# A change to a kernel

A Trainium2 kernel in raw Bass for eight cores. Each change is traced through the code before it is run; then its result is given, and at the end why.

## The inputs

From the reference program:

~~~python
D_MODEL = 2048
BATCH = 8
SEQ = 2048
DEPTH = 1
HEAD_DIM = 128
N_HEADS_A = 8
N_HEADS_B = 8
D_A = N_HEADS_A * HEAD_DIM
D_B = N_HEADS_B * HEAD_DIM
D_MIX = D_A + D_B
IDX_HEADS = 16
IDX_DIM = 64
DSA_TOPK_MAX = 256
MOBA_BLOCK = 256
MOBA_TOPK_MAX = 3
DSA_Q_CHUNK = 64
MOBA_Q_CHUNK = 16
RMS_EPS = 1e-6
NEG_INF = -1e30
COL_WIDTHS = [D_A, D_A, D_A, D_A,
              IDX_HEADS * IDX_DIM, IDX_DIM, IDX_HEADS,
              D_B, D_B, D_B, D_B]
D_IN = sum(COL_WIDTHS)
COL_SPLITS = [int(s) for s in np.cumsum(COL_WIDTHS)[:-1]]
def setup_inputs(seed: int = 0) -> dict:
    key = jax.random.key(seed)
    ks = jax.random.split(key, 12)
    nrm = jax.random.normal
    x = nrm(ks[0], (BATCH, SEQ, D_MODEL), jnp.float32)
    c = nrm(ks[1], (BATCH, D_MODEL), jnp.float32)
    w_ada = nrm(ks[2], (DEPTH, D_MODEL, 3 * D_MODEL), jnp.float32) * (0.5 * D_MODEL ** -0.5)
    b_ada = 0.01 * nrm(ks[3], (DEPTH, 3 * D_MODEL), jnp.float32)
    g_norm = 1.0 + 0.02 * nrm(ks[4], (DEPTH, D_MODEL), jnp.float32)
    w_in = nrm(ks[5], (DEPTH, D_MODEL, D_IN), jnp.float32) * D_MODEL ** -0.5
    q_norm_a = 1.0 + 0.02 * nrm(ks[6], (DEPTH, HEAD_DIM), jnp.float32)
    k_norm_a = 1.0 + 0.02 * nrm(ks[7], (DEPTH, HEAD_DIM), jnp.float32)
    k_norm_idx = 1.0 + 0.02 * nrm(ks[8], (DEPTH, IDX_DIM), jnp.float32)
    q_norm_b = 1.0 + 0.02 * nrm(ks[9], (DEPTH, HEAD_DIM), jnp.float32)
    k_norm_b = 1.0 + 0.02 * nrm(ks[10], (DEPTH, HEAD_DIM), jnp.float32)
    w_out = nrm(ks[11], (DEPTH, D_MIX, D_MODEL), jnp.float32) * D_MIX ** -0.5
    return {"x": x, "c": c, "w_ada": w_ada, "b_ada": b_ada, "g_norm": g_norm, "w_in": w_in,
            "q_norm_a": q_norm_a, "k_norm_a": k_norm_a, "k_norm_idx": k_norm_idx,
            "q_norm_b": q_norm_b, "k_norm_b": k_norm_b, "w_out": w_out}
~~~

## The kernel

This version passes the check below. Parts that the changes do not touch are left out, as marked.

~~~python
import numpy as np
import ml_dtypes
import concourse.bass as bass
import concourse.mybir as mybir
from contextlib import ExitStack
from concourse.bass_utils import run_bass_kernel_spmd
F32 = mybir.dt.float32
BF16 = mybir.dt.bfloat16
U8 = mybir.dt.uint8
AF = mybir.ActivationFunctionType
ALU = mybir.AluOpType
AX = mybir.AxisListType
L = 2048
D = 2048
NB = 16
DIN = 9296
NIT = 14
TOPK = 256
MASKV = -60000.0
EPS = 1e-6
NEG = -1.0e30
QB = ((0, 1024, 2048, 3072), (5200, 6224, 7248, 8272))
class Sem:
    def __init__(self, name, step=1):
        self.name = name
        self.step = step
        self.handle = None
        self.count = 0
        self.value = {}
    def up(self, *event):
        self.count += self.step
        self.value[event] = self.count
        return self.handle, self.step
    def at(self, *event):
        return self.handle, self.value.get(event, 1)
class Dry:
    def _op(self, *args, **kwargs):
        return self
    then_inc = wait_ge = matmul = transpose = activation = dma_start = memset = max = _op
    tensor_copy = tensor_tensor = tensor_scalar = scalar_tensor_tensor = tensor_reduce = reciprocal = affine_select = _op
def chunks(n, w=512):
    return [(c0, min(w, n - c0)) for c0 in range(0, n, w)]
def mtoff(i):
    return 2048 * i - 64 * i * (i - 1)
def build_nc():
    nc = bass.Bass("TRN2", target_bir_lowering=False)
    def dram(n, s, dt=F32, kind="ExternalInput"):
        return nc.dram_tensor(n, s, dt, kind=kind).ap()
    x_d = dram("x", [L, D])
    c2_d = dram("c2", [128, 16])
    wada_d = dram("w_ada", [D, 3 * D])
    bsh_d = dram("bsh", [128, 16])
    bsc_d = dram("bsc", [128, 16])
    bgate_d = dram("bgate", [1, D])
    g2_d = dram("g2", [128, 16])
    win_d = dram("w_in", [D, DIN])
    gains_d = dram("gains", [128, 5])
    wout_d = dram("w_out", [D, D])
    identf_d = dram("identf", [128, 128])
    pow2_d = dram("pow2", [128, 32])
    biasc_d = dram("biasc", [128, 152])
    cbf_d = dram("cbf", [128, 1664], BF16)
    out_d = dram("out", [L, D], kind="ExternalOutput")
    wada_v = wada_d.rearrange("(kh kl) n -> kl kh n", kl=128)
# ... lines 65 to 67 left out
    def sb(n, s, dt):
        return es.enter_context(nc.sbuf_tensor(n, s, dt))
    with es:
        hT_t = sb("hT", [128, 16 * 2048], BF16)
        R1 = sb("R1", [128, 33792], BF16)
        RP = sb("RP", [128, 8448], BF16)
# ... lines 74 to 77 left out
        RT = sb("RT", [128, 2560], BF16)
# ... lines 79 to 82 left out
        gatebc = sb("gatebc", [128, D], F32)
        identf = sb("identf_s", [128, 128], F32)
        cbf = sb("cbf_s", [128, 1664], BF16)
        pow2 = sb("pow2_s", [128, 32], F32)
        small = sb("small", [128, 640], F32)
        onesf = sb("onesf", [128, 128], F32)
        ksb = sb("ksb", [128, 8], BF16)[:, :]
        PS = [es.enter_context(nc.psum_tensor("ps%d" % i, [128, 512], F32))[:, :] for i in range(8)]
        hT = hT_t[:, :].rearrange("p (a t) -> p a t", a=16)
# ... lines 92 to 94 left out
        stgA = [R1[:, 8192 * i:8192 * (i + 1)].bitcast(F32).rearrange("p (a n) -> p a n", a=16) for i in range(2)]
        modrow = R1[:, 16384:16384 + 12288].bitcast(F32)
        bgrow = R1[0:1, 28672:28672 + 4096].bitcast(F32)
        xt = [RP[:, 0:4096].bitcast(F32), RP[:, 4096:8192].bitcast(F32)]
# ... lines 99 to 102 left out
        stg = [t[:, :].rearrange("p (a n) -> p a n", a=16) for t in stg_t]
# ... lines 104 to 108 left out
        junk = wvz_t[:, 0:2048]
# ... lines 110 to 128 left out
        sc = small[:, 0:16]
        Avec = small[:, 16:32]
        Shv = small[:, 32:48]
        bsh = small[:, 48:64]
        bsc = small[:, 64:80]
        g2 = small[:, 80:96]
        gains = small[:, 96:101]
        gq = small[:, 104:120]
        ss = small[:, 120:121]
        std = small[:, 121:122]
        rstd = small[:, 122:123]
# ... lines 140 to 142 left out
        c2 = small[:, 336:352]
        tmp16 = small[:, 352:368]
        epsc = small[:, 368:369]
        biasc = small[:, 400:552]
# ... lines 147 to 150 left out
        xos = [xt[0][:, i * 512:(i + 1) * 512] for i in range(4)]
        ots = [xt[1][:, i * 512:(i + 1) * 512] for i in range(4)]
        wob = hT
        d_const = Sem("d_const", 16)
        d_ada = [Sem("d_ada%d" % i, 16) for i in range(2)]
        d_x = [Sem("d_x%d" % i, 16) for i in range(2)]
        d_w = [Sem("d_w%d" % i, 16) for i in range(2)]
        d_xo = [Sem("d_xo%d" % i, 16) for i in range(4)]
        d_out = [Sem("d_out%d" % i, 16) for i in range(4)]
        t_mod = Sem("t_mod")
        t_x = Sem("t_x")
        t_proj = Sem("t_proj")
        t_nsum = Sem("t_nsum")
        t_lg = Sem("t_lg")
        t_score = Sem("t_score")
        t_mask = Sem("t_mask")
        t_gate = Sem("t_gate")
        t_s = Sem("t_s")
        t_pv = Sem("t_pv")
        t_out = Sem("t_out")
        a_mod = Sem("a_mod")
        a_x = Sem("a_x")
# ... lines 173 to 181 left out
        v_mod = Sem("v_mod")
        v_x = Sem("v_x")
        v_norm = Sem("v_norm")
        v_proj = Sem("v_proj")
        v_dg = Sem("v_dg")
        v_top = Sem("v_top")
        v_mask = Sem("v_mask")
        v_gate = Sem("v_gate")
        v_y = Sem("v_y")
        v_wo = Sem("v_wo")
        v_out = Sem("v_out")
        p_const = Sem("p_const")
# ... lines 194 to 196 left out
        p_wo = Sem("p_wo")
        sems = [d_const, *d_ada, *d_x, *d_w, *d_xo, *d_out, t_mod, t_x, t_proj, t_nsum, t_lg, t_score, t_mask, t_gate,
                t_s, t_pv, t_out, a_mod, a_x, a_sq, a_rs, a_proj, a_relu, a_score, a_mask, a_gate, a_exp, a_den,
                v_mod, v_x, v_norm, v_proj, v_dg, v_top, v_mask, v_gate, v_y, v_wo, v_out,
                p_const, p_cast, p_ki, p_top, p_wo]
        NSLAB = 9 + 64
        def slab(n):
            if n < 8:
                return 4096 + 128 * n, 128, [(wq, 0, 128, ("qi", n - 1, 3) if n else None)]
            if n == 8:
                return 5120, 80, [(wk[:, :, 0:64], 0, 64, None), (wk[:, :, 64:128], 0, 64, None), (wwi, 64, 80, None)]
            u, r = divmod(n - 9, 4)
            dst = (wq, wk, wv, wz)[r]
            last = (("q", u - 1, 3), ("k", u - 1, 3), ("v", u - 1, 3), ("z", u - 1, 3))[r] if u else None
            return QB[u // 8][r] + 128 * (u % 8), 128, [(dst, 0, 128, last)]
        def order_s(u):
            k = 0
            for j in range(4):
                for i in range(4 * j + 4):
                    yield j, i, (max(4 * j, i) - 4 * j) * 128, k
                    k += 1
        def sp(e):
            for dst, src in ((identf[:, :], identf_d), (cbf[:, :], cbf_d), (pow2[:, :], pow2_d), (biasc, biasc_d), (c2, c2_d),
                             (bsh, bsh_d), (bsc, bsc_d), (g2, g2_d), (gains, gains_d), (bgrow, bgate_d)):
                e.dma_start(out=dst, in_=src).then_inc(*d_const.up("all"))
            for ci in range(24):
                if ci >= 2:
                    e.wait_ge(*t_mod.at("ada", ci - 2))
                e.dma_start(out=stgA[ci % 2], in_=wada_v[:, :, ci * 256:(ci + 1) * 256]).then_inc(*d_ada[ci % 2].up(ci))
            for tb in range(NB):
                if tb >= 2:
                    e.wait_ge(*t_x.at(tb - 2, 3))
                e.dma_start(out=xt[tb % 2], in_=x_d[tb * 128:(tb + 1) * 128, :]).then_inc(*d_x[tb % 2].up(tb))
            for n in range(NSLAB):
                c0, ncol, casts = slab(n)
                if n >= 2:
                    e.wait_ge(*p_cast.at(n - 2))
                if n in (9, 10):
                    e.wait_ge(*v_mask.at(15))
                e.dma_start(out=stg[n % 2][:, :, 0:ncol], in_=win_v[:, :, c0:c0 + ncol]).then_inc(*d_w[n % 2].up(n))
            def wo_load(cc):
                if cc >= 2:
                    e.wait_ge(*p_wo.at(cc - 2, 14))
                    e.wait_ge(*v_wo.at(cc - 2, 15))
                else:
                    e.wait_ge(*p_cast.at(NSLAB - 2 + (cc + NSLAB) % 2))
                sl = (cc + NSLAB) % 2
                e.dma_start(out=stg[sl], in_=wout_v[:, :, cc * 128:(cc + 1) * 128]).then_inc(*d_w[sl].up("wo", cc))
            for cc in range(4):
                wo_load(cc)
            e.wait_ge(*t_pv.at(15, 39))
            e.wait_ge(*v_y.at(15, 3))
            nt = 0
            for dc in range(4):
                if dc < 3:
                    for cc in range(4 * dc + 4, 4 * dc + 8):
                        wo_load(cc)
                for tb in range(NB):
                    sl = nt % 4
                    if nt >= 4:
                        e.wait_ge(*v_out.at(nt - 4))
                    e.dma_start(out=xos[sl], in_=x_d[tb * 128:(tb + 1) * 128, dc * 512:(dc + 1) * 512]).then_inc(*d_xo[sl].up(nt))
                    e.wait_ge(*v_out.at(nt))
                    e.dma_start(out=out_d[tb * 128:(tb + 1) * 128, dc * 512:(dc + 1) * 512], in_=ots[sl]).then_inc(*d_out[sl].up(nt))
                    nt += 1
            for sl in range(4):
                e.wait_ge(*d_out[sl].at(60 + sl))
        def pool(e):
            e.memset(onesf[:, :], 1.0).then_inc(*p_const.up("ones"))
            e.memset(epsc, EPS).then_inc(*p_const.up("eps"))
            def cast(n):
                c0, ncol, casts = slab(n)
                e.wait_ge(*d_w[n % 2].at(n))
                for dst, s0, s1, last in casts:
                    if last is not None:
                        e.wait_ge(*t_proj.at(*last))
                    e.tensor_copy(out=dst, in_=stg[n % 2][:, :, s0:s1]).then_inc(*p_cast.up(n))
            e.wait_ge(*a_x.at(15))
            for n in range(9):
                cast(n)
            for tc in range(4):
                e.wait_ge(*v_norm.at("ki", tc))
            e.wait_ge(*t_proj.at("qi", 7, 3))
            e.tensor_copy(out=kiT_hi[64:128, :], in_=kiT[64:128, :]).then_inc(*p_ki.up("copy"))
            e.memset(kiT_hi[0:64, :], 0.0).then_inc(*p_ki.up("hi"))
            e.wait_ge(*p_ki.at("copy"))
            e.memset(kiT[64:128, :], 0.0).then_inc(*p_ki.up("lo"))
            for tb in range(NB):
                a = accs[tb % 4]
                e.wait_ge(*a_score.at(tb))
                if tb >= 2:
                    e.wait_ge(*v_top.at("range", tb))
                e.affine_select(out=a[:, tb * 128:(tb + 1) * 128], in_=a[:, tb * 128:(tb + 1) * 128], pattern=[[-1, 128]],
                                compare_op=ALU.is_ge, fill=NEG, base=0, channel_multiplier=1).then_inc(*p_top.up(tb))
            e.wait_ge(*v_mask.at(15))
            e.wait_ge(*t_mask.at(15, 3))
            e.wait_ge(*t_score.at(15, 3))
            e.memset(bmT, 0.0).then_inc(*p_const.up("bmT"))
            for n in range(9, NSLAB):
                cast(n)
            e.wait_ge(*t_proj.at("z", 15, 3))
            for cc in range(16):
                sl = (cc + NSLAB) % 2
                e.wait_ge(*d_w[sl].at("wo", cc))
                for mh in range(0, 16, 2):
                    e.tensor_tensor(out=wob[:, mh, cc * 128:(cc + 1) * 128], in0=stg[sl][:, mh, :],
                                    in1=gatebc[:, cc * 128:(cc + 1) * 128], op=ALU.mult).then_inc(*p_wo.up(cc, mh))
        def act(e):
            e.wait_ge(*d_const.at("all"))
            e.activation(out=sc, in_=c2, func=AF.Silu).then_inc(*a_mod.up("silu"))
            for q in range(4):
                e.wait_ge(*t_mod.at("gate", q))
                e.activation(out=gatebc[:, q * 512:(q + 1) * 512], in_=PS[3 + q % 2], func=AF.Identity).then_inc(*a_mod.up("gate", q))
            e.wait_ge(*v_mod.at("A"))
            for tb in range(NB):
                sl = tb % 2
                e.wait_ge(*d_x[sl].at(tb))
                e.activation(out=junk, in_=xt[sl], func=AF.Square, accum_out=ss).then_inc(*a_x.up("ss", tb))
                e.wait_ge(*a_x.at("ss", tb))
                if tb:
                    e.wait_ge(*v_x.at("rstd", tb - 1))
                e.activation(out=std, in_=ss, func=AF.Sqrt, bias=EPS, scale=1.0 / D).then_inc(*a_x.up("std", tb))
                for g in (0, 2):
                    e.wait_ge(*t_x.at(tb, g))
                    for qd in range(4):
                        dh = 4 * g + qd
                        e.activation(out=hT[:, dh, tb * 128:(tb + 1) * 128], in_=PS[g][:, qd * 128:(qd + 1) * 128], func=AF.Identity,
                                     bias=Shv[:, dh:dh + 1], scale=Avec[:, dh:dh + 1]).then_inc(*a_x.up(tb, g) if qd == 3 else a_x.up())
                if tb == 15:
                    a_x.value[(15,)] = a_x.value[(15, 2)]
            def rsqrt(n, pb, ndim, *event):
                e.wait_ge(*t_nsum.at(*event))
                if n is not None:
                    e.wait_ge(*v_norm.at(*n))
                e.activation(out=sd, in_=PS[pb], func=AF.Ln, bias=epsc, scale=1.0 / ndim).then_inc(*a_rs.up("ln", *event))
                e.wait_ge(*a_rs.at("ln", *event))
                e.activation(out=sd, in_=sd, func=AF.Exp, scale=-0.5).then_inc(*a_rs.up(*event))
# ... lines 334 to 372 left out
            for u in range(16):
# ... lines 374 to 397 left out
                for j, i, c0, k in order_s(u):
# ... lines 399 to 406 left out
                    if i == 4 * j + 3:
# ... lines 408 to 413 left out
                        e.wait_ge(*a_den.at("ln", u, j))
                        e.activation(out=sd, in_=sd, func=AF.Exp, scale=-1.0).then_inc(*a_den.up(u, j))
        def dve(e):
            for ci in range(24):
                e.wait_ge(*t_mod.at("ada", ci))
                e.tensor_copy(out=modrow[0:1, ci * 256:(ci + 1) * 256], in_=PS[ci % 2][0:1, 0:256]).then_inc(*v_mod.up("row", ci))
            e.wait_ge(*t_mod.at("T"))
            e.wait_ge(*d_const.at("all"))
            e.tensor_tensor(out=Shv, in0=PS[2][:, 0:16], in1=bsh, op=ALU.add).then_inc(*v_mod.up("sh"))
            e.tensor_tensor(out=tmp16, in0=PS[2][:, 16:32], in1=bsc, op=ALU.add).then_inc(*v_mod.up("tmp"))
            e.wait_ge(*v_mod.at("tmp"))
            e.scalar_tensor_tensor(out=Avec, in0=tmp16, scalar=1.0, in1=g2, op0=ALU.add, op1=ALU.mult).then_inc(*v_mod.up("A"))
            e.tensor_tensor(out=modrow[0:1, 4096:6144], in0=modrow[0:1, 4096:6144], in1=bgrow, op=ALU.add).then_inc(*v_mod.up("gate"))
            for u in range(16):
                col = 0 if u < 8 else 3
                fac = (128.0 ** -0.5) * (2.0 ** (u % 8 + 1))
                e.tensor_scalar(out=gq[:, u:u + 1], in0=gains[:, col:col + 1], scalar1=fac, scalar2=None,
                                op0=ALU.mult).then_inc(*v_mod.up("gq"))
            for tb in range(NB):
                sl = tb % 2
                e.wait_ge(*a_x.at("std", tb))
                e.reciprocal(out=rstd, in_=std).then_inc(*v_x.up("rstd", tb))
                e.wait_ge(*v_x.at("rstd", tb))
                e.tensor_scalar(out=xt[sl], in0=xt[sl], scalar1=rstd, scalar2=None, op0=ALU.mult).then_inc(*v_x.up(tb))
                for g in (1, 3):
                    e.wait_ge(*t_x.at(tb, g))
                    for qd in range(4):
                        dh = 4 * g + qd
                        e.tensor_scalar(out=hT[:, dh, tb * 128:(tb + 1) * 128], in0=PS[g][:, qd * 128:(qd + 1) * 128],
                                        scalar1=Avec[:, dh:dh + 1], scalar2=Shv[:, dh:dh + 1], op0=ALU.mult,
                                        op1=ALU.add).then_inc(*v_x.up(tb, g))
            def normed(pb, gcol, dst, *event):
                e.wait_ge(*a_rs.at(*event))
                e.scalar_tensor_tensor(out=dst, in0=PS[pb], scalar=gcol, in1=sd, op0=ALU.mult, op1=ALU.mult).then_inc(*v_norm.up(*event))
# ... lines 448 to 450 left out
            for tb in range(NB):
                e.wait_ge(*t_proj.at("wi", tb))
                e.tensor_copy(out=wtok[:, tb, :], in_=PS[4 + tb % 2][:, 0:16]).then_inc(*v_proj.up("wi", tb))
            def build_dg(tb):
                if tb >= 2:
                    e.wait_ge(*t_score.at(tb - 2, (tb - 2) // 4))
                else:
                    e.wait_ge(*v_proj.at("wi", 15))
                    if tb:
                        e.wait_ge(*t_proj.at("ki", 0, 3))
                e.tensor_tensor(out=dgs[tb % 2], in0=ident_bf.unsqueeze(1).to_broadcast([128, 16, 128]),
                                in1=wtok[:, tb, :].unsqueeze(2).to_broadcast([128, 16, 128]), op=ALU.mult).then_inc(*v_dg.up(tb))
# ... lines 463 to 514 left out
            for u in range(16):
# ... lines 516 to 545 left out
                for j in range(4):
                    e.wait_ge(*a_den.at(u, j))
                    e.tensor_tensor(out=sd, in0=sd, in1=szT[:, j * 512:(j + 1) * 512], op=ALU.mult).then_inc(*v_y.up("w", u, j))
                    e.wait_ge(*v_y.at("w", u, j))
                    e.tensor_tensor(out=yT[:, u, j * 512:(j + 1) * 512], in0=PS[4 + 2 * (j % 2)], in1=sd, op=ALU.mult).then_inc(*v_y.up(u, j))
            nt = 0
            def wo_cast(cc):
                sl = (cc + NSLAB) % 2
                e.wait_ge(*d_w[sl].at("wo", cc))
                for mh in range(1, 16, 2):
                    e.tensor_tensor(out=wob[:, mh, cc * 128:(cc + 1) * 128], in0=stg[sl][:, mh, :],
                                    in1=gatebc[:, cc * 128:(cc + 1) * 128], op=ALU.mult).then_inc(*v_wo.up(cc, mh))
            for cc in range(4):
                wo_cast(cc)
            for dc in range(4):
                if dc < 3:
                    for cc in range(4 * dc + 4, 4 * dc + 8):
                        wo_cast(cc)
                for tb in range(NB):
                    sl = nt % 4
                    e.wait_ge(*t_out.at(nt))
                    e.wait_ge(*d_xo[sl].at(nt))
                    if nt >= 4:
                        e.wait_ge(*d_out[sl].at(nt - 4))
                    e.tensor_tensor(out=ots[sl], in0=PS[nt % 4], in1=xos[sl], op=ALU.add).then_inc(*v_out.up(nt))
                    nt += 1
        t_score_no = {}
        n_sc = 0
        for tb in range(NB):
# ... lines 575 to 577 left out
        def pe(e):
            e.wait_ge(*a_mod.at("silu"))
            for ci in range(24):
                e.wait_ge(*d_ada[ci % 2].at(ci))
                if ci >= 2:
                    e.wait_ge(*v_mod.at("row", ci - 2))
                for kh in range(16):
                    ins = e.matmul(out=PS[ci % 2][0:1, 0:256], lhsT=sc[:, kh:kh + 1], rhs=stgA[ci % 2][:, kh, :],
                                   start=(kh == 0), stop=(kh == 15))
                ins.then_inc(*t_mod.up("ada", ci))
            e.wait_ge(*d_const.at("all"))
            e.wait_ge(*v_mod.at("row", 23))
            for j in range(32):
                ins = e.matmul(out=PS[2][:, j:j + 1], lhsT=modrow[0:1, j * 128:(j + 1) * 128], rhs=identf[0:1, 0:1], start=True, stop=True)
            ins.then_inc(*t_mod.up("T"))
            e.wait_ge(*v_mod.at("gate"))
            e.wait_ge(*p_const.at("ones"))
            for q in range(4):
                if q >= 2:
                    e.wait_ge(*a_mod.at("gate", q - 2))
                e.matmul(out=PS[3 + q % 2], lhsT=onesf[0:1, 0:128], rhs=modrow[0:1, 4096 + q * 512:4096 + (q + 1) * 512],
                         start=True, stop=True).then_inc(*t_mod.up("gate", q))
            e.wait_ge(*a_mod.at("gate", 3))
            for tb in range(NB):
                e.wait_ge(*v_x.at(tb))
                for g in range(4):
                    if tb and g % 2 == 0:
                        e.wait_ge(*a_x.at(tb - 1, g))
                    elif tb:
                        e.wait_ge(*v_x.at(tb - 1, g))
                    for qd in range(4):
                        dh = 4 * g + qd
                        ins = e.transpose(out=PS[g][:, qd * 128:(qd + 1) * 128], in_=xt[tb % 2][:, dh * 128:(dh + 1) * 128],
                                          identity=identf[:, :])
                    ins.then_inc(*t_x.up(tb, g))
            def proj(w, tc, pb, *event):
                for dh in range(16):
                    ins = e.matmul(out=PS[pb], lhsT=w[:, dh, :], rhs=hT[:, dh, tc * 512:(tc + 1) * 512], start=(dh == 0), stop=(dh == 15))
                ins.then_inc(*t_proj.up(*event))
            def nsum(pb, mat, sq, *event):
                e.wait_ge(*a_sq.at(*event))
                e.matmul(out=PS[pb], lhsT=mat, rhs=sq, start=True, stop=True).then_inc(*t_nsum.up(*event))
            e.wait_ge(*a_x.at(15, 2))
            e.wait_ge(*v_x.at(15, 3))
# ... lines 622 to 635 left out
            for tb in range(NB):
                if tb >= 2:
                    e.wait_ge(*v_proj.at("wi", tb - 2))
                for dh in range(16):
                    ins = e.matmul(out=PS[4 + tb % 2][:, 0:16], lhsT=hT[:, dh, tb * 128:(tb + 1) * 128], rhs=wwi[:, dh, :],
                                   start=(dh == 0), stop=(dh == 15))
                ins.then_inc(*t_proj.up("wi", tb))
            e.wait_ge(*p_ki.at("lo"))
            e.wait_ge(*v_norm.at("ki", 3))
            nl = [0, 0]
            nm = 0
            def logits(tb, h, c0, cw):
                n = nl[0]
                if n >= 4:
                    e.wait_ge(*a_relu.at(n - 4))
                e.matmul(out=PS[n % 4][:, 0:cw], lhsT=qiT[:, h // 2, tb * 128:(tb + 1) * 128], rhs=(kiT, kiT_hi)[h % 2][:, c0:c0 + cw],
                         start=True, stop=True).then_inc(*t_lg.up(n))
                nl[0] += 1
            for pi in range(8):
# ... lines 655 to 673 left out
                for tb in (2 * pi, 2 * pi + 1):
                    e.wait_ge(*v_mask.at(tb))
                    for g, i0 in enumerate(range(0, tb + 1, 4)):
                        if nm >= 2:
                            e.wait_ge(*a_mask.at(*mask_groups[nm - 2]))
                        for q_, i in enumerate(range(i0, min(i0 + 4, tb + 1))):
                            ins = e.transpose(out=PS[6 + nm % 2][:, q_ * 64:(q_ + 1) * 64].bitcast(BF16), in_=mtok[:, i * 128:(i + 1) * 128],
# ... lines 681 to 760 left out
                def pv(j, i, c0, k):
                    e.wait_ge(*a_exp.at(u, k))
                    e.matmul(out=PS[4 + 2 * (j % 2)][:, c0:512], lhsT=Vv[:, i, :], rhs=Pt[k % 4][:, c0:512], start=(i == 0), stop=(i == 4 * j + 3))
                    e.matmul(out=PS[5 + 2 * (j % 2)][:, c0:512], lhsT=ones_bf, rhs=Pt[k % 4][:, c0:512], start=(i == 0),
                             stop=(i == 4 * j + 3)).then_inc(*t_pv.up(u, k))
# ... lines 766 to 785 left out
            for dc in range(4):
                e.wait_ge(*p_wo.at(4 * dc + 3, 14))
                e.wait_ge(*v_wo.at(4 * dc + 3, 15))
# ... lines 789 to 801 left out
        for s in sems:
            s.count = 0
            s.handle = es.enter_context(nc.semaphore(s.name))
# ... lines 805 to 811 left out
def _consts():
    identf = np.eye(128, dtype=np.float32)
    pow2 = np.tile((2.0 ** -(np.arange(32) + 1.0)).astype(np.float32)[None, :], (128, 1))
# ... lines 815 to 824 left out
    at = np.zeros((128, 128), np.float32)
# ... lines 826 to 850 left out
    gains = np.stack([np.asarray(inputs["q_norm_a"], np.float32)[0], np.asarray(inputs["k_norm_a"], np.float32)[0],
                      np.concatenate([kni, kni]), np.asarray(inputs["q_norm_b"], np.float32)[0],
                      np.asarray(inputs["k_norm_b"], np.float32)[0]], axis=1).astype(np.float32)
    identf, pow2, cbf, biasc = _consts()
# ... lines 855 to 863 left out
_NC_CACHE = {}
def kernel(**inputs):
    if "nc" not in _NC_CACHE:
        _NC_CACHE["nc"] = build_nc()
    nc = _NC_CACHE["nc"]
    maps = _in_maps(inputs)
    res = run_bass_kernel_spmd(nc, maps, core_ids=list(range(8)))
    out = np.stack([np.asarray(r["out"], np.float32) for r in res.results], axis=0)
    return out
~~~

## The check

Each version is built for the chip and then run in the instruction-level simulator with its race detector on. The run must end, and the outputs must be finite and agree with the reference within bounds. A version can fail by a data race, a semaphore race, a deadlock, NaN or inf, wrong values, a read of memory that it has not written, or a refusal by the build. The simulator fills memory that was never written with NaN and refuses most reads of bytes that still belong to an earlier tile.

## Change 1, to the kernel above

~~~diff
--- before.py
+++ after.py
@@ -61,7 +61,6 @@
     biasc_d = dram("biasc", [128, 152])
     cbf_d = dram("cbf", [128, 1664], BF16)
     out_d = dram("out", [L, D], kind="ExternalOutput")
-    wada_v = wada_d.rearrange("(kh kl) n -> kl kh n", kl=128)
     win_v = win_d.rearrange("(dh dl) n -> dl dh n", dl=128)
     wout_v = wout_d.rearrange("(mh ml) n -> ml mh n", ml=128)
     es = ExitStack()
@@ -84,7 +83,7 @@
         identf = sb("identf_s", [128, 128], F32)
         cbf = sb("cbf_s", [128, 1664], BF16)
         pow2 = sb("pow2_s", [128, 32], F32)
-        small = sb("small", [128, 640], F32)
+        small = sb("small", [128, 704], F32)
         onesf = sb("onesf", [128, 128], F32)
         ksb = sb("ksb", [128, 8], BF16)[:, :]
         PS = [es.enter_context(nc.psum_tensor("ps%d" % i, [128, 512], F32))[:, :] for i in range(8)]
@@ -92,9 +91,11 @@
         qiT = R1[:, 0:16384].rearrange("p (a t) -> p a t", a=8)
         maskv = R1[:, 16384:33792]
         yT = R1[:, 0:32768].rearrange("p (a t) -> p a t", a=16)
-        stgA = [R1[:, 8192 * i:8192 * (i + 1)].bitcast(F32).rearrange("p (a n) -> p a n", a=16) for i in range(2)]
-        modrow = R1[:, 16384:16384 + 12288].bitcast(F32)
-        bgrow = R1[0:1, 28672:28672 + 4096].bitcast(F32)
+        adaw = [R1[:, 8192 * i:8192 * (i + 1)].bitcast(F32) for i in range(4)]
+        adas = RP[:, 0:8192].bitcast(F32)
+        xs = [R1[:, 4096 * i:4096 * (i + 1)].bitcast(F32) for i in range(8)]
+        gadaw = [R1[:, 16384 + 4096 * i:16384 + 4096 * (i + 1)].bitcast(F32) for i in range(3)]
+        gadas = R1[:, 28672:32768].bitcast(F32)
         xt = [RP[:, 0:4096].bitcast(F32), RP[:, 4096:8192].bitcast(F32)]
         qT = RP[:, 0:2048]
         kT = RP[:, 2048:4096]
@@ -134,9 +135,9 @@
         g2 = small[:, 80:96]
         gains = small[:, 96:101]
         gq = small[:, 104:120]
-        ss = small[:, 120:121]
-        std = small[:, 121:122]
-        rstd = small[:, 122:123]
+        ss = small[:, 640:656]
+        std = small[:, 656:672]
+        rstd = small[:, 672:688]
         gt = small[:, 296:304]
         m8 = small[:, 304:312]
         ksum = small[:, 312:320]
@@ -152,8 +153,9 @@
         ots = [xt[1][:, i * 512:(i + 1) * 512] for i in range(4)]
         wob = hT
         d_const = Sem("d_const", 16)
-        d_ada = [Sem("d_ada%d" % i, 16) for i in range(2)]
-        d_x = [Sem("d_x%d" % i, 16) for i in range(2)]
+        d_ada = [Sem("d_ada%d" % i, 16) for i in range(4)]
+        d_gada = [Sem("d_gada%d" % i, 16) for i in range(3)]
+        d_x = [Sem("d_x%d" % i, 16) for i in range(8)]
         d_w = [Sem("d_w%d" % i, 16) for i in range(2)]
         d_xo = [Sem("d_xo%d" % i, 16) for i in range(4)]
         d_out = [Sem("d_out%d" % i, 16) for i in range(4)]
@@ -180,6 +182,7 @@
         a_exp = Sem("a_exp")
         a_den = Sem("a_den")
         v_mod = Sem("v_mod")
+        v_ada = Sem("v_ada")
         v_x = Sem("v_x")
         v_norm = Sem("v_norm")
         v_proj = Sem("v_proj")
@@ -188,16 +191,15 @@
         v_mask = Sem("v_mask")
         v_gate = Sem("v_gate")
         v_y = Sem("v_y")
-        v_wo = Sem("v_wo")
         v_out = Sem("v_out")
         p_const = Sem("p_const")
         p_cast = Sem("p_cast")
         p_ki = Sem("p_ki")
         p_top = Sem("p_top")
         p_wo = Sem("p_wo")
-        sems = [d_const, *d_ada, *d_x, *d_w, *d_xo, *d_out, t_mod, t_x, t_proj, t_nsum, t_lg, t_score, t_mask, t_gate,
+        sems = [d_const, *d_ada, *d_gada, v_ada, *d_x, *d_w, *d_xo, *d_out, t_mod, t_x, t_proj, t_nsum, t_lg, t_score, t_mask, t_gate,
                 t_s, t_pv, t_out, a_mod, a_x, a_sq, a_rs, a_proj, a_relu, a_score, a_mask, a_gate, a_exp, a_den,
-                v_mod, v_x, v_norm, v_proj, v_dg, v_top, v_mask, v_gate, v_y, v_wo, v_out,
+                v_mod, v_x, v_norm, v_proj, v_dg, v_top, v_mask, v_gate, v_y, v_out,
                 p_const, p_cast, p_ki, p_top, p_wo]
         NSLAB = 9 + 64
         def slab(n):
@@ -216,17 +218,21 @@
                     yield j, i, (max(4 * j, i) - 4 * j) * 128, k
                     k += 1
         def sp(e):
-            for dst, src in ((identf[:, :], identf_d), (cbf[:, :], cbf_d), (pow2[:, :], pow2_d), (biasc, biasc_d), (c2, c2_d),
-                             (bsh, bsh_d), (bsc, bsc_d), (g2, g2_d), (gains, gains_d), (bgrow, bgate_d)):
-                e.dma_start(out=dst, in_=src).then_inc(*d_const.up("all"))
-            for ci in range(24):
-                if ci >= 2:
-                    e.wait_ge(*t_mod.at("ada", ci - 2))
-                e.dma_start(out=stgA[ci % 2], in_=wada_v[:, :, ci * 256:(ci + 1) * 256]).then_inc(*d_ada[ci % 2].up(ci))
+            e.dma_start(out=c2, in_=c2_d).then_inc(*d_const.up("c"))
+            for kh in range(16):
+                if kh >= 4:
+                    e.wait_ge(*v_ada.at(kh - 4, 1))
+                e.dma_start(out=adaw[kh % 4], in_=wada_d[kh * 128:(kh + 1) * 128, 0:4096]).then_inc(*d_ada[kh % 4].up(kh))
+                if kh == 3:
+                    for dst, src in ((identf[:, :], identf_d), (cbf[:, :], cbf_d), (pow2[:, :], pow2_d), (biasc, biasc_d), (bsh, bsh_d),
+                                     (bsc, bsc_d), (g2, g2_d), (gains, gains_d), (gatebc[:, :], bgate_d.to_broadcast([128, D]))):
+                        e.dma_start(out=dst, in_=src).then_inc(*d_const.up("all"))
             for tb in range(NB):
-                if tb >= 2:
-                    e.wait_ge(*t_x.at(tb - 2, 3))
-                e.dma_start(out=xt[tb % 2], in_=x_d[tb * 128:(tb + 1) * 128, :]).then_inc(*d_x[tb % 2].up(tb))
+                if tb < 8:
+                    e.wait_ge(*v_ada.at(12 + tb // 2, 1))
+                else:
+                    e.wait_ge(*t_x.at(tb // 4 - 2, 15))
+                e.dma_start(out=xs[tb % 8], in_=x_d[tb * 128:(tb + 1) * 128, :]).then_inc(*d_x[tb % 8].up(tb))
             for n in range(NSLAB):
                 c0, ncol, casts = slab(n)
                 if n >= 2:
@@ -234,10 +240,16 @@
                 if n in (9, 10):
                     e.wait_ge(*v_mask.at(15))
                 e.dma_start(out=stg[n % 2][:, :, 0:ncol], in_=win_v[:, :, c0:c0 + ncol]).then_inc(*d_w[n % 2].up(n))
+                if 1 <= n <= 8:
+                    for kh in (2 * n - 2, 2 * n - 1):
+                        if kh >= 3:
+                            e.wait_ge(*v_ada.at("gate", kh - 3))
+                        else:
+                            e.wait_ge(*t_x.at(3, 15))
+                        e.dma_start(out=gadaw[kh % 3], in_=wada_d[kh * 128:(kh + 1) * 128, 4096:6144]).then_inc(*d_gada[kh % 3].up(kh))
             def wo_load(cc):
                 if cc >= 2:
-                    e.wait_ge(*p_wo.at(cc - 2, 14))
-                    e.wait_ge(*v_wo.at(cc - 2, 15))
+                    e.wait_ge(*p_wo.at(cc - 2))
                 else:
                     e.wait_ge(*p_cast.at(NSLAB - 2 + (cc + NSLAB) % 2))
                 sl = (cc + NSLAB) % 2
@@ -246,19 +258,14 @@
                 wo_load(cc)
             e.wait_ge(*t_pv.at(15, 39))
             e.wait_ge(*v_y.at(15, 3))
-            nt = 0
-            for dc in range(4):
-                if dc < 3:
-                    for cc in range(4 * dc + 4, 4 * dc + 8):
-                        wo_load(cc)
-                for tb in range(NB):
-                    sl = nt % 4
-                    if nt >= 4:
-                        e.wait_ge(*v_out.at(nt - 4))
-                    e.dma_start(out=xos[sl], in_=x_d[tb * 128:(tb + 1) * 128, dc * 512:(dc + 1) * 512]).then_inc(*d_xo[sl].up(nt))
-                    e.wait_ge(*v_out.at(nt))
-                    e.dma_start(out=out_d[tb * 128:(tb + 1) * 128, dc * 512:(dc + 1) * 512], in_=ots[sl]).then_inc(*d_out[sl].up(nt))
-                    nt += 1
+            for nt in range(64):
+                dc, tb = divmod(nt, 16)
+                sl = nt % 4
+                if nt >= 4:
+                    e.wait_ge(*v_out.at(nt - 4))
+                e.dma_start(out=xos[sl], in_=x_d[tb * 128:(tb + 1) * 128, dc * 512:(dc + 1) * 512]).then_inc(*d_xo[sl].up(nt))
+                if nt % 4 == 3 and nt < 48:
+                    wo_load(nt // 4 + 4)
             for sl in range(4):
                 e.wait_ge(*d_out[sl].at(60 + sl))
         def pool(e):
@@ -271,7 +278,6 @@
                     if last is not None:
                         e.wait_ge(*t_proj.at(*last))
                     e.tensor_copy(out=dst, in_=stg[n % 2][:, :, s0:s1]).then_inc(*p_cast.up(n))
-            e.wait_ge(*a_x.at(15))
             for n in range(9):
                 cast(n)
             for tc in range(4):
@@ -295,35 +301,29 @@
             for n in range(9, NSLAB):
                 cast(n)
             e.wait_ge(*t_proj.at("z", 15, 3))
+            e.wait_ge(*v_mod.at("gate", 3))
             for cc in range(16):
                 sl = (cc + NSLAB) % 2
                 e.wait_ge(*d_w[sl].at("wo", cc))
-                for mh in range(0, 16, 2):
-                    e.tensor_tensor(out=wob[:, mh, cc * 128:(cc + 1) * 128], in0=stg[sl][:, mh, :],
-                                    in1=gatebc[:, cc * 128:(cc + 1) * 128], op=ALU.mult).then_inc(*p_wo.up(cc, mh))
+                e.tensor_tensor(out=wob[:, :, cc * 128:(cc + 1) * 128], in0=stg[sl],
+                                in1=gatebc[:, cc * 128:(cc + 1) * 128].unsqueeze(1).to_broadcast([128, 16, 128]),
+                                op=ALU.mult).then_inc(*p_wo.up(cc))
         def act(e):
-            e.wait_ge(*d_const.at("all"))
+            e.wait_ge(*d_const.at("c"))
             e.activation(out=sc, in_=c2, func=AF.Silu).then_inc(*a_mod.up("silu"))
-            for q in range(4):
-                e.wait_ge(*t_mod.at("gate", q))
-                e.activation(out=gatebc[:, q * 512:(q + 1) * 512], in_=PS[3 + q % 2], func=AF.Identity).then_inc(*a_mod.up("gate", q))
-            e.wait_ge(*v_mod.at("A"))
-            for tb in range(NB):
-                sl = tb % 2
-                e.wait_ge(*d_x[sl].at(tb))
-                e.activation(out=junk, in_=xt[sl], func=AF.Square, accum_out=ss).then_inc(*a_x.up("ss", tb))
-                e.wait_ge(*a_x.at("ss", tb))
-                if tb:
-                    e.wait_ge(*v_x.at("rstd", tb - 1))
-                e.activation(out=std, in_=ss, func=AF.Sqrt, bias=EPS, scale=1.0 / D).then_inc(*a_x.up("std", tb))
-                for g in (0, 2):
-                    e.wait_ge(*t_x.at(tb, g))
-                    for qd in range(4):
-                        dh = 4 * g + qd
-                        e.activation(out=hT[:, dh, tb * 128:(tb + 1) * 128], in_=PS[g][:, qd * 128:(qd + 1) * 128], func=AF.Identity,
-                                     bias=Shv[:, dh:dh + 1], scale=Avec[:, dh:dh + 1]).then_inc(*a_x.up(tb, g) if qd == 3 else a_x.up())
-                if tb == 15:
-                    a_x.value[(15,)] = a_x.value[(15, 2)]
+            for G in range(4):
+                for tb in range(4 * G, 4 * G + 4):
+                    e.wait_ge(*d_x[tb % 8].at(tb))
+                    if tb:
+                        e.wait_ge(*a_x.at("std", tb - 1))
+                    e.activation(out=junk, in_=xs[tb % 8], func=AF.Square, accum_out=ss[:, tb:tb + 1]).then_inc(*a_x.up("ss", tb))
+                    e.wait_ge(*a_x.at("ss", tb))
+                    e.activation(out=std[:, tb:tb + 1], in_=ss[:, tb:tb + 1], func=AF.Sqrt, bias=EPS, scale=1.0 / D).then_inc(*a_x.up("std", tb))
+                e.wait_ge(*v_mod.at("A"))
+                for dh in range(0, 16, 2):
+                    e.wait_ge(*t_x.at(G, dh))
+                    e.activation(out=hT[:, dh, G * 512:(G + 1) * 512], in_=PS[dh % 8], func=AF.Identity,
+                                 bias=Shv[:, dh:dh + 1], scale=Avec[:, dh:dh + 1]).then_inc(*a_x.up(G, dh))
             def rsqrt(n, pb, ndim, *event):
                 e.wait_ge(*t_nsum.at(*event))
                 if n is not None:
@@ -413,35 +413,52 @@
                         e.activation(out=sd, in_=PS[5 + 2 * (j % 2)], func=AF.Ln).then_inc(*a_den.up("ln", u, j))
                         e.wait_ge(*a_den.at("ln", u, j))
                         e.activation(out=sd, in_=sd, func=AF.Exp, scale=-1.0).then_inc(*a_den.up(u, j))
+            for nt in range(64):
+                dc, tb = divmod(nt, 16)
+                e.wait_ge(*v_out.at(nt))
+                e.dma_start(out=out_d[tb * 128:(tb + 1) * 128, dc * 512:(dc + 1) * 512], in_=ots[nt % 4]).then_inc(*d_out[nt % 4].up(nt))
         def dve(e):
-            for ci in range(24):
-                e.wait_ge(*t_mod.at("ada", ci))
-                e.tensor_copy(out=modrow[0:1, ci * 256:(ci + 1) * 256], in_=PS[ci % 2][0:1, 0:256]).then_inc(*v_mod.up("row", ci))
-            e.wait_ge(*t_mod.at("T"))
+            e.wait_ge(*a_mod.at("silu"))
+            for kh in range(16):
+                e.wait_ge(*d_ada[kh % 4].at(kh))
+                for hf in range(2):
+                    part, w = adas[:, 2048 * hf:2048 * (hf + 1)], adaw[kh % 4][:, 2048 * hf:2048 * (hf + 1)]
+                    if kh:
+                        e.wait_ge(*v_ada.at(kh - 1, hf))
+                        e.scalar_tensor_tensor(out=part, in0=w, scalar=sc[:, kh:kh + 1], in1=part, op0=ALU.mult, op1=ALU.add).then_inc(*v_ada.up(kh, hf))
+                    else:
+                        e.tensor_scalar(out=part, in0=w, scalar1=sc[:, 0:1], scalar2=None, op0=ALU.mult).then_inc(*v_ada.up(kh, hf))
             e.wait_ge(*d_const.at("all"))
-            e.tensor_tensor(out=Shv, in0=PS[2][:, 0:16], in1=bsh, op=ALU.add).then_inc(*v_mod.up("sh"))
-            e.tensor_tensor(out=tmp16, in0=PS[2][:, 16:32], in1=bsc, op=ALU.add).then_inc(*v_mod.up("tmp"))
-            e.wait_ge(*v_mod.at("tmp"))
-            e.scalar_tensor_tensor(out=Avec, in0=tmp16, scalar=1.0, in1=g2, op0=ALU.add, op1=ALU.mult).then_inc(*v_mod.up("A"))
-            e.tensor_tensor(out=modrow[0:1, 4096:6144], in0=modrow[0:1, 4096:6144], in1=bgrow, op=ALU.add).then_inc(*v_mod.up("gate"))
             for u in range(16):
                 col = 0 if u < 8 else 3
                 fac = (128.0 ** -0.5) * (2.0 ** (u % 8 + 1))
                 e.tensor_scalar(out=gq[:, u:u + 1], in0=gains[:, col:col + 1], scalar1=fac, scalar2=None,
                                 op0=ALU.mult).then_inc(*v_mod.up("gq"))
-            for tb in range(NB):
-                sl = tb % 2
-                e.wait_ge(*a_x.at("std", tb))
-                e.reciprocal(out=rstd, in_=std).then_inc(*v_x.up("rstd", tb))
-                e.wait_ge(*v_x.at("rstd", tb))
-                e.tensor_scalar(out=xt[sl], in0=xt[sl], scalar1=rstd, scalar2=None, op0=ALU.mult).then_inc(*v_x.up(tb))
-                for g in (1, 3):
-                    e.wait_ge(*t_x.at(tb, g))
-                    for qd in range(4):
-                        dh = 4 * g + qd
-                        e.tensor_scalar(out=hT[:, dh, tb * 128:(tb + 1) * 128], in0=PS[g][:, qd * 128:(qd + 1) * 128],
-                                        scalar1=Avec[:, dh:dh + 1], scalar2=Shv[:, dh:dh + 1], op0=ALU.mult,
-                                        op1=ALU.add).then_inc(*v_x.up(tb, g))
+            e.wait_ge(*t_mod.at("T"))
+            e.tensor_tensor(out=Shv, in0=PS[2][:, 0:16], in1=bsh, op=ALU.add).then_inc(*v_mod.up("sh"))
+            e.tensor_tensor(out=tmp16, in0=PS[2][:, 16:32], in1=bsc, op=ALU.add).then_inc(*v_mod.up("tmp"))
+            e.wait_ge(*v_mod.at("tmp"))
+            e.scalar_tensor_tensor(out=Avec, in0=tmp16, scalar=1.0, in1=g2, op0=ALU.add, op1=ALU.mult).then_inc(*v_mod.up("A"))
+            for G in range(4):
+                for tb in range(4 * G, 4 * G + 4):
+                    e.wait_ge(*a_x.at("std", tb))
+                    e.reciprocal(out=rstd[:, tb:tb + 1], in_=std[:, tb:tb + 1]).then_inc(*v_x.up("rstd", tb))
+                    e.wait_ge(*v_x.at("rstd", tb))
+                    e.tensor_scalar(out=xs[tb % 8], in0=xs[tb % 8], scalar1=rstd[:, tb:tb + 1], scalar2=None, op0=ALU.mult).then_inc(*v_x.up("xn", tb))
+                e.wait_ge(*v_mod.at("A"))
+                for dh in range(1, 16, 2):
+                    e.wait_ge(*t_x.at(G, dh))
+                    e.tensor_scalar(out=hT[:, dh, G * 512:(G + 1) * 512], in0=PS[dh % 8], scalar1=Avec[:, dh:dh + 1],
+                                    scalar2=Shv[:, dh:dh + 1], op0=ALU.mult, op1=ALU.add).then_inc(*v_x.up(G, dh))
+            for kh in range(16):
+                e.wait_ge(*d_gada[kh % 3].at(kh))
+                if kh:
+                    e.wait_ge(*v_ada.at("gate", kh - 1))
+                    e.scalar_tensor_tensor(out=gadas, in0=gadaw[kh % 3], scalar=sc[:, kh:kh + 1], in1=gadas, op0=ALU.mult,
+                                           op1=ALU.add).then_inc(*v_ada.up("gate", kh))
+                else:
+                    e.wait_ge(*t_x.at(3, 15))
+                    e.tensor_scalar(out=gadas, in0=gadaw[0], scalar1=sc[:, 0:1], scalar2=None, op0=ALU.mult).then_inc(*v_ada.up("gate", kh))
             def normed(pb, gcol, dst, *event):
                 e.wait_ge(*a_rs.at(*event))
                 e.scalar_tensor_tensor(out=dst, in0=PS[pb], scalar=gcol, in1=sd, op0=ALU.mult, op1=ALU.mult).then_inc(*v_norm.up(*event))
@@ -451,6 +468,10 @@
             for tb in range(NB):
                 e.wait_ge(*t_proj.at("wi", tb))
                 e.tensor_copy(out=wtok[:, tb, :], in_=PS[4 + tb % 2][:, 0:16]).then_inc(*v_proj.up("wi", tb))
+            for q in range(4):
+                e.wait_ge(*t_mod.at("gate", q))
+                e.tensor_tensor(out=gatebc[:, q * 512:(q + 1) * 512], in0=PS[6 + q % 2], in1=gatebc[:, q * 512:(q + 1) * 512],
+                                op=ALU.add).then_inc(*v_mod.up("gate", q))
             def build_dg(tb):
                 if tb >= 2:
                     e.wait_ge(*t_score.at(tb - 2, (tb - 2) // 4))
@@ -548,27 +569,13 @@
                     e.tensor_tensor(out=sd, in0=sd, in1=szT[:, j * 512:(j + 1) * 512], op=ALU.mult).then_inc(*v_y.up("w", u, j))
                     e.wait_ge(*v_y.at("w", u, j))
                     e.tensor_tensor(out=yT[:, u, j * 512:(j + 1) * 512], in0=PS[4 + 2 * (j % 2)], in1=sd, op=ALU.mult).then_inc(*v_y.up(u, j))
-            nt = 0
-            def wo_cast(cc):
-                sl = (cc + NSLAB) % 2
-                e.wait_ge(*d_w[sl].at("wo", cc))
-                for mh in range(1, 16, 2):
-                    e.tensor_tensor(out=wob[:, mh, cc * 128:(cc + 1) * 128], in0=stg[sl][:, mh, :],
-                                    in1=gatebc[:, cc * 128:(cc + 1) * 128], op=ALU.mult).then_inc(*v_wo.up(cc, mh))
-            for cc in range(4):
-                wo_cast(cc)
-            for dc in range(4):
-                if dc < 3:
-                    for cc in range(4 * dc + 4, 4 * dc + 8):
-                        wo_cast(cc)
-                for tb in range(NB):
-                    sl = nt % 4
-                    e.wait_ge(*t_out.at(nt))
-                    e.wait_ge(*d_xo[sl].at(nt))
-                    if nt >= 4:
-                        e.wait_ge(*d_out[sl].at(nt - 4))
-                    e.tensor_tensor(out=ots[sl], in0=PS[nt % 4], in1=xos[sl], op=ALU.add).then_inc(*v_out.up(nt))
-                    nt += 1
+            for nt in range(64):
+                sl = nt % 4
+                e.wait_ge(*t_out.at(nt))
+                e.wait_ge(*d_xo[sl].at(nt))
+                if nt >= 4:
+                    e.wait_ge(*d_out[sl].at(nt - 4))
+                e.tensor_tensor(out=ots[sl], in0=PS[nt % 4], in1=xos[sl], op=ALU.add).then_inc(*v_out.up(nt))
         t_score_no = {}
         n_sc = 0
         for tb in range(NB):
@@ -576,40 +583,29 @@
                 t_score_no[tb, ch] = n_sc
                 n_sc += 1
         def pe(e):
-            e.wait_ge(*a_mod.at("silu"))
-            for ci in range(24):
-                e.wait_ge(*d_ada[ci % 2].at(ci))
-                if ci >= 2:
-                    e.wait_ge(*v_mod.at("row", ci - 2))
-                for kh in range(16):
-                    ins = e.matmul(out=PS[ci % 2][0:1, 0:256], lhsT=sc[:, kh:kh + 1], rhs=stgA[ci % 2][:, kh, :],
-                                   start=(kh == 0), stop=(kh == 15))
-                ins.then_inc(*t_mod.up("ada", ci))
+            e.wait_ge(*v_ada.at(15, 1))
+            e.wait_ge(*p_const.at("ones"))
+            for j in range(32):
+                ins = e.matmul(out=PS[2][:, j:j + 1], lhsT=adas[:, j * 128:(j + 1) * 128], rhs=onesf[:, 0:1], start=True, stop=True)
+            ins.then_inc(*t_mod.up("T"))
+            e.wait_ge(*v_mod.at("tmp"))
             e.wait_ge(*d_const.at("all"))
-            e.wait_ge(*v_mod.at("row", 23))
-            for j in range(32):
-                ins = e.matmul(out=PS[2][:, j:j + 1], lhsT=modrow[0:1, j * 128:(j + 1) * 128], rhs=identf[0:1, 0:1], start=True, stop=True)
-            ins.then_inc(*t_mod.up("T"))
-            e.wait_ge(*v_mod.at("gate"))
-            e.wait_ge(*p_const.at("ones"))
-            for q in range(4):
-                if q >= 2:
-                    e.wait_ge(*a_mod.at("gate", q - 2))
-                e.matmul(out=PS[3 + q % 2], lhsT=onesf[0:1, 0:128], rhs=modrow[0:1, 4096 + q * 512:4096 + (q + 1) * 512],
-                         start=True, stop=True).then_inc(*t_mod.up("gate", q))
-            e.wait_ge(*a_mod.at("gate", 3))
-            for tb in range(NB):
-                e.wait_ge(*v_x.at(tb))
-                for g in range(4):
-                    if tb and g % 2 == 0:
-                        e.wait_ge(*a_x.at(tb - 1, g))
-                    elif tb:
-                        e.wait_ge(*v_x.at(tb - 1, g))
-                    for qd in range(4):
-                        dh = 4 * g + qd
-                        ins = e.transpose(out=PS[g][:, qd * 128:(qd + 1) * 128], in_=xt[tb % 2][:, dh * 128:(dh + 1) * 128],
+            for G in range(4):
+                for tb in range(4 * G, 4 * G + 4):
+                    e.wait_ge(*v_x.at("xn", tb))
+                for dh in range(16):
+                    if dh >= 8 and dh % 2 == 0:
+                        e.wait_ge(*a_x.at(G, dh - 8))
+                    elif dh >= 8:
+                        e.wait_ge(*v_x.at(G, dh - 8))
+                    elif G and dh % 2 == 0:
+                        e.wait_ge(*a_x.at(G - 1, dh + 8))
+                    elif G:
+                        e.wait_ge(*v_x.at(G - 1, dh + 8))
+                    for tb in range(4 * G, 4 * G + 4):
+                        ins = e.transpose(out=PS[dh % 8][:, (tb % 4) * 128:(tb % 4 + 1) * 128], in_=xs[tb % 8][:, dh * 128:(dh + 1) * 128],
                                           identity=identf[:, :])
-                    ins.then_inc(*t_x.up(tb, g))
+                    ins.then_inc(*t_x.up(G, dh))
             def proj(w, tc, pb, *event):
                 for dh in range(16):
                     ins = e.matmul(out=PS[pb], lhsT=w[:, dh, :], rhs=hT[:, dh, tc * 512:(tc + 1) * 512], start=(dh == 0), stop=(dh == 15))
@@ -617,8 +613,8 @@
             def nsum(pb, mat, sq, *event):
                 e.wait_ge(*a_sq.at(*event))
                 e.matmul(out=PS[pb], lhsT=mat, rhs=sq, start=True, stop=True).then_inc(*t_nsum.up(*event))
-            e.wait_ge(*a_x.at(15, 2))
-            e.wait_ge(*v_x.at(15, 3))
+            e.wait_ge(*a_x.at(3, 14))
+            e.wait_ge(*v_x.at(3, 15))
             for p in range(8):
                 e.wait_ge(*p_cast.at(p))
                 for tc in range(4):
@@ -640,6 +636,11 @@
                     ins = e.matmul(out=PS[4 + tb % 2][:, 0:16], lhsT=hT[:, dh, tb * 128:(tb + 1) * 128], rhs=wwi[:, dh, :],
                                    start=(dh == 0), stop=(dh == 15))
                 ins.then_inc(*t_proj.up("wi", tb))
+            e.wait_ge(*v_ada.at("gate", 15))
+            for q in range(4):
+                if q >= 2:
+                    e.wait_ge(*v_mod.at("gate", q - 2))
+                e.matmul(out=PS[6 + q % 2], lhsT=onesf[:, :], rhs=gadas[:, q * 512:(q + 1) * 512], start=True, stop=True).then_inc(*t_mod.up("gate", q))
             e.wait_ge(*p_ki.at("lo"))
             e.wait_ge(*v_norm.at("ki", 3))
             nl = [0, 0]
@@ -676,6 +677,8 @@
                     for g, i0 in enumerate(range(0, tb + 1, 4)):
                         if nm >= 2:
                             e.wait_ge(*a_mask.at(*mask_groups[nm - 2]))
+                        else:
+                            e.wait_ge(*v_mod.at("gate", 2 + nm))
                         for q_, i in enumerate(range(i0, min(i0 + 4, tb + 1))):
                             ins = e.transpose(out=PS[6 + nm % 2][:, q_ * 64:(q_ + 1) * 64].bitcast(BF16), in_=mtok[:, i * 128:(i + 1) * 128],
                                               identity=ident_bf)
@@ -784,8 +787,7 @@
             nt = 0
             e.wait_ge(*v_y.at(15, 3))
             for dc in range(4):
-                e.wait_ge(*p_wo.at(4 * dc + 3, 14))
-                e.wait_ge(*v_wo.at(4 * dc + 3, 15))
+                e.wait_ge(*p_wo.at(4 * dc + 3))
                 for tb in range(NB):
                     if nt >= 4:
                         e.wait_ge(*v_out.at(nt - 4))
~~~

### Trace

1. Hunks in order.
- `wada_v` is removed; `small` goes from 640 to 704 columns (+256 bytes per partition).
- `stgA`, `modrow`, `bgrow` give way to `adaw` (4 slots, R1), `adas` (RP 0:8192), `xs` (8 slots, R1), `gadaw` (3 slots, R1 16384:28672) and `gadas` (R1 28672:32768).
- `ss`, `std`, `rstd` become 16 columns each, in 640:688.
- `d_ada` grows to 4, `d_gada` (3) and `v_ada` are new, `d_x` grows to 8, `v_wo` goes.
- SP: `c2` alone as `d_const.up("c")`, 16 row-block loads of w_ada, nine constants after kh = 3, x loads, gate loads among slabs 1 to 8, output loop without stores.
- Pool: the `a_x.at(15)` wait goes; one broadcast multiply per `cc`.
- ACT: waits `d_const.at("c")`; norm in groups of four; issues the stores.
- DVE: accumulates ada in SBUF, gate accumulation, bias add into `gatebc`; loses `wo_cast`.
- PE: 32 column sums into PS[2], grouped transposes over PS[0..7], gate sums into PS[6..7], and new mask waits.

2. Accumulation slots. `adaw[kh % 4]` is loaded after `v_ada.at(kh - 4, 1)`. For kh = 4 that is v_ada = 8, reached after both halves of block 0. For kh = 15 it waits for block 11. One load at most is outstanding per `d_ada` slot, because DVE waited on that slot's earlier load before producing `v_ada`. `adas` first trip is a `tensor_scalar` write; kh = 1 waits `v_ada.at(0, hf)` before reading `part`. This place is ordered.

3. x into R1. `xs[0]` and `xs[1]` are the two halves of `adaw[0]`; tb = 0, 1 wait `v_ada.at(12, 1)`, the last use of that slot. tb = 7 waits `v_ada.at(15, 1)`. tb = 8 waits `t_x.at(0, 15)`, tb = 15 waits `t_x.at(1, 15)`. ACT's Square read precedes `std`, then DVE's `xn`, then the transposes, so those waits also cover it.

4. Does removing `a_x.at(15)` on Pool expose `junk`? `junk` is `wvz_t[:, 0:2048]`; slabs 0 to 8 write `wq`, `wk`, `wwi`. The first `wv` cast is slab 11, behind Pool's `v_mask.at(15)`; slab 8's `wwi` cast, also into `wvz_t`, follows that slab's load, which waits `p_cast.at(6)`, hence `t_proj("qi", 5, 3)`, which PE reaches after `a_x.at(3, 14)`. The definitions of `wq` and `wk` are left out. Slab loads also follow the `t_x.at(1, 15)` wait on SP, when `adas` is dead.

5. The constant semaphore. SP writes `e.dma_start(out=c2, in_=c2_d).then_inc(*d_const.up("c"))`, giving value 16. It then issues kh = 0, 1, 2, 3, none of which waits since `if kh >= 4`. At kh = 3 it issues nine DMAs with `d_const.up("all")`, so `all` ends at 160. ACT opens with `e.wait_ge(*d_const.at("c"))`, that is `d_const >= 16`.
Question: can the nine meet the 16 instead of `c2`? Nothing on SP waits for `c2` before issuing `identf` or `cbf`. No wait depends on ACT's `silu` at that point either: kh < 4 has none. So ten DMAs can be in flight on one semaphore while ACT waits for the first sixteen increments.
The Trainium skill's DMA page states that completion is not FIFO per issuing engine, and that two DMAs in flight sharing one semaphore let a later one's engine completions fill the earlier one's count. Sixteen could be, for example, 12 from `c2` and 4 from `identf`. ACT would then read `c2` while part of it has not landed. The previous version waited only for `all`, a total that every DMA must reach. This is a wait that different increments can meet, and a possible early read of `c2` behind it.

6. Other waits on `d_const`. DVE and PE use `at("all")` = 160, the total of all ten, which is sound. `gatebc` is filled by the broadcast load inside that total and is read by DVE after it.

7. PSUM in the norm. Column sums fill PS[2][:, 0:32]; PE waits `v_mod.at("tmp")` before G = 0, dh = 2 overwrites that bank, and both DVE reads precede it. dh = 8 waits `a_x.at(0, 0)`, dh = 9 waits `v_x.at(0, 1)`; G = 1, dh = 0 waits `a_x.at(0, 8)`. At G = 3 PE ends with `a_x.at(3, 14)` and `v_x.at(3, 15)`. Each bank is evacuated before reuse.

8. Scalars. `rstd[:, tb]` is waited through `v_x.at("rstd", tb)` before its use as a pointer scalar; `Avec` through `v_mod.at("A")` on ACT and DVE. Columns 640:688 fit in 704. `ss` is waited by `a_x.at("ss", tb)`.

9. Gate loads. kh = 0, 1, 2 wait `t_x.at(3, 15)`; kh = 3 waits `v_ada.at("gate", 0)`. `gadas` is `xs[7]`, written after `t_x.at(3, 15)` on DVE.
Is there a cycle? DVE sits in this loop until kh = 15, issued after slab 8, which waits `p_cast.at(6)`, hence `t_proj("qi", 5, 3)`. The qi loop on PE and its evacuation are partly left out. DVE's printed order goes from `normed` to the `wi` loop with three lines omitted, so a DVE evacuation of qi cannot be read there. No printed line forms a cycle.

10. Gate sums in PS[6..7]. PE has passed `v_proj.at("wi", 13)`, which on in-order DVE follows the earlier `ki` work. q = 2, 3 wait `v_mod.at("gate", 0)` and `at("gate", 1)`. Mask transposes nm = 0, 1 wait `v_mod.at("gate", 2)` and `at("gate", 3)`. Closed on the printed lines. `maskv` overlays `gadas`, but ACT writes follow mask transposes, and matmuls on PE finish in program order, so the gate sums have read it.

11. Output tail. SP at nt = 15 issues `wo_load(7)`, waiting `p_wo.at(5)`; PE at nt = 16 waits `p_wo.at(7)`. The xo load at nt = 15 needs only `v_out.at(11)`, so no cycle appears. At nt = 47 the load is cc = 15, the last. ACT stores `ots[nt % 4]` after `v_out.at(nt)`, and DVE rewrites the slot after `d_out[sl].at(nt - 4)`. Pool's operands lie in SBUF; `stg[sl]` is reused after `p_wo.at(cc - 2)`, now one increment per `cc`.

12. Weighing. The only fault with its lines in view is step 5. It stands at the start of the kernel, before any value is computed, and it does not depend on a hidden line: SP has no wait between the `c2` load and the nine loads that raise the same semaphore, and ACT waits for a partial count. The unseen qi evacuation leaves a smaller chance of a hang. The forecast is that the race detector reports the wait on `d_const` as a semaphore race, ahead of any data consequence on `c2`.

Verdict before the run: it fails with a semaphore race (chance of passing: 13 in 100).

### Result

The version failed with a semaphore race.

~~~text
SemaphoreRace: Activation (I-17989) waits for semaphore $100 d_const >= 16, which can be met by SP (I-28108) (incremented it to 16) and also by SP (I-28113) (incremented it to 32): on hardware the wait may pass after either.
~~~

## Trying a fix

Step 5 found it: I-17989 is the `d_const.at("c")` wait for 16, I-28108 likely the `c2` load and I-28113 a constant load issued behind it. The count of `c2` needs a semaphore that no other load raises; the other printed DMA semaphores keep one load outstanding.

~~~diff
--- before.py
+++ after.py
@@ -154,4 +154,5 @@
         wob = hT
         d_const = Sem("d_const", 16)
+        d_c = Sem("d_c", 16)
         d_ada = [Sem("d_ada%d" % i, 16) for i in range(4)]
         d_gada = [Sem("d_gada%d" % i, 16) for i in range(3)]
@@ -198,5 +199,5 @@
         p_top = Sem("p_top")
         p_wo = Sem("p_wo")
-        sems = [d_const, *d_ada, *d_gada, v_ada, *d_x, *d_w, *d_xo, *d_out, t_mod, t_x, t_proj, t_nsum, t_lg, t_score, t_mask, t_gate,
+        sems = [d_const, d_c, *d_ada, *d_gada, v_ada, *d_x, *d_w, *d_xo, *d_out, t_mod, t_x, t_proj, t_nsum, t_lg, t_score, t_mask, t_gate,
                 t_s, t_pv, t_out, a_mod, a_x, a_sq, a_rs, a_proj, a_relu, a_score, a_mask, a_gate, a_exp, a_den,
                 v_mod, v_x, v_norm, v_proj, v_dg, v_top, v_mask, v_gate, v_y, v_out,
@@ -219,5 +220,5 @@
                     k += 1
         def sp(e):
-            e.dma_start(out=c2, in_=c2_d).then_inc(*d_const.up("c"))
+            e.dma_start(out=c2, in_=c2_d).then_inc(*d_c.up("c"))
             for kh in range(16):
                 if kh >= 4:
@@ -310,5 +311,5 @@
                                 op=ALU.mult).then_inc(*p_wo.up(cc))
         def act(e):
-            e.wait_ge(*d_const.at("c"))
+            e.wait_ge(*d_c.at("c"))
             e.activation(out=sc, in_=c2, func=AF.Silu).then_inc(*a_mod.up("silu"))
             for G in range(4):
~~~

Only the `c2` load raises `d_c`, so 16 there means that `c2` has landed. The nine other loads make `all` 144, still their full total, and `c2` is read only by ACT behind its own wait. One more semaphore is a small cost. The remaining risk is a later fault that the early stop hid, in the reused regions or in the left-out evacuations around the gate accumulation; the printed waits show none. Chance of passing: 81 in 100.

The patched version passed the check.

The run bears out that the partial wait on `d_const` was the only fault the check finds in this version; the patched version was not run on a chip. The patch cures the fault: only the `c2` load raises `d_c`. It costs one more semaphore and gives up no overlap, since SP still issues the nine constant loads without waiting for `c2`. No other printed place needs mending.

## Why change 1 failed

The deciding rule is the one behind the race report: where a wait counts the increment of a DMA still in flight, an increment that it does not count is safe only when it is ordered after the wait, or after the increments that the wait counts. The nine constant loads were ordered after neither. Before the change ACT waited for `all`, the total of every constant load, so no subset could satisfy it.

On a chip, up to 16 engines finish a DMA independently, as the Trainium skill's DMA page says, so ACT's Silu could read part of `c2` before it landed (not run).

The trace in hindsight. Step 5 decided it, and the patched version, which changes only the semaphore of the `c2` load and its wait, passes.

Step 6's total of 160 over ten loads is right for the failing version. Step 2 is false in "v_ada = 8" for kh = 4: `v_ada` rises by one per half, so `v_ada.at(0, 1)` is 2. Its conclusion stands, since 2 is reached after both halves of block 0.

Step 4 left `wq` and `wk` open, and step 9 the qi evacuation; both rested on left-out lines. The patched version settles for the check that neither stops the run. Step 7's bank order and step 11's tail also stand unchanged in it.

To carry over. When a change splits an early wait for one DMA out of a semaphore that further unwaited DMAs also raise, check whether their increments can meet that partial count.
